# A change to a kernel

A Trainium2 kernel in Tile. Each change is traced through the code before it is run; then its result is given, and at the end why.

## The inputs

From the reference program:

~~~python
D_MODEL = 1024
BATCH = 1
SEQ = 512
DEPTH = 2
N_EVEN = (DEPTH + 1) // 2
N_ODD = DEPTH // 2
BLOCK = 128
D_FF = 2816
EPS = 1e-6
SB_HEADS = 8
SB_HEAD_DIM = 64
SB_WIDTH = SB_HEADS * SB_HEAD_DIM
SG_GROUPS = 8
SG_GROUP_DIM = 64
SG_WIDTH = SG_GROUPS * SG_GROUP_DIM
SG_CHUNK = 128
EVEN_IN = 3 * SB_WIDTH + 2 * SG_WIDTH
EVEN_MIX = SB_WIDTH + SG_WIDTH
MLA_HEADS = 16
MLA_NOPE = 64
MLA_ROPE = 32
MLA_QK = MLA_NOPE + MLA_ROPE
MLA_V = 64
MLA_Q_LORA = 512
MLA_KV_LORA = 256
MLA_IN = MLA_Q_LORA + MLA_KV_LORA + MLA_ROPE
MLA_MIX = MLA_HEADS * MLA_V
ROPE_THETA = 10000.0
MEM_TOKENS = 256
MEM_HEADS = 4
MEM_HEAD_DIM = D_MODEL // MEM_HEADS
kernel_name = 'hybrid_sb_gmlp_mla_macaron_trunk'
~~~

The reference program's inputs, by name, type and shape:

~~~text
x: float32 [1, 512, 1024]
mem: float32 [1, 256, 1024]
positions: int32 [1, 512]
ffn_pre_norm: float32 [2, 1024]
ffn_pre_w_gu: float32 [2, 1024, 5632]
ffn_pre_w_down: float32 [2, 2816, 1024]
mix_norm: float32 [2, 1024]
sbg_w_in: float32 [1, 1024, 2560]
sgu_ln_gain: float32 [1, 512]
sgu_ln_bias: float32 [1, 512]
sgu_w: float32 [1, 8, 128, 128]
sgu_b: float32 [1, 8, 128]
sbg_w_out: float32 [1, 1024, 1024]
mla_w_in: float32 [1, 1024, 800]
mla_q_lora_gain: float32 [1, 512]
mla_kv_lora_gain: float32 [1, 256]
mla_w_uq: float32 [1, 512, 1536]
mla_w_ukv: float32 [1, 256, 2048]
mla_q_gain: float32 [1, 96]
mla_k_gain: float32 [1, 96]
mla_w_out: float32 [1, 1024, 1024]
xmem_norm: float32 [2, 1024]
xmem_mem_norm: float32 [2, 1024]
xmem_wq: float32 [2, 1024, 1024]
xmem_wkv: float32 [2, 1024, 2048]
xmem_q_gain: float32 [2, 256]
xmem_k_gain: float32 [2, 256]
xmem_wo: float32 [2, 1024, 1024]
ffn_post_norm: float32 [2, 1024]
ffn_post_w_gu: float32 [2, 1024, 5632]
ffn_post_w_down: float32 [2, 2816, 1024]
~~~

## The kernel

This version passes the check below. Parts that the changes do not touch are left out, as marked.

~~~python
from contextlib import ExitStack
import concourse.bass as bass
import concourse.tile as tile
from concourse import mybir
from concourse.masks import make_identity
F32 = mybir.dt.float32
F32R = mybir.dt.float32r
I32 = mybir.dt.int32
AF = mybir.ActivationFunctionType
ALU = mybir.AluOpType
AX = mybir.AxisListType
P = 128
D = 1024
S = 512
KT = D // P
NT = S // P
FF = 2816
NFF = FF // P
EPS = 1e-6
M = 256
MT = M // P
class Trunk:
    def __init__(self, ctx, tc, a, stop=None):
# ... lines 24 to 27 left out
        self.cp = e(tc.tile_pool(name="const", bufs=1))
        self.xp = e(tc.tile_pool(name="xres", bufs=1))
        self.wr = e(tc.tile_pool(name="wraw", bufs=3))
        self.ws = e(tc.tile_pool(name="wsplit", bufs=4))
        self.hp = e(tc.tile_pool(name="hsplit", bufs=1))
        self.sp = e(tc.tile_pool(name="small", bufs=2))
        self.pA = e(tc.tile_pool(name="psA", bufs=2, space=bass.MemoryType.PSUM))
        self.constants()
    def queued(self):
        return self.tc.issue_after(self.pe.ins)
    def nm(self, s):
        self.uid += 1
        return f"{s}_{self.uid}"
    def t(self, pool, shape, tag, dt=F32, bufs=None):
        kw = {} if bufs is None else {"bufs": bufs}
        return pool.tile(shape, dt, tag=tag, name=self.nm(tag), **kw)
    def constants(self):
# ... lines 45 to 49 left out
        nc.scalar.dma_start(out=self.gc, in_=a["gcols"])
        self.first = self.first_gran(a["w_gu0"][0]) if self.stop in (None, 1) else None
        for f in range(2 if self.first else 0, KT):
            nc.sync.dma_start(out=self.x[f], in_=a["xT"][f])
        ps = self.psA()
        for _ in range(7):
            nc.tensor.matmul(ps[:, 0:P], lhsT=self.ones, rhs=self.ones, start=True, stop=True)
        self.ident = self.t(cp, [P, P], "ident")
        make_identity(nc, self.ident)
        self.rbc = self.t(cp, [P, S], "rbc")
    def split(self, hi, lo, src, eng_hi="act", eng_lo="dve"):
        nc = self.nc
        if eng_hi == "act":
            nc.scalar.copy(out=hi, in_=src)
        else:
            nc.vector.tensor_copy(out=hi, in_=src)
        e = nc.vector if eng_lo == "dve" else nc.gpsimd
        e.tensor_tensor(out=lo, in0=src, in1=hi.bitcast(F32), op=ALU.subtract)
    def first_gran(self, src):
        nc = self.nc
        raw = self.t(self.wr, [P, KT * P], "wr")
        hi = self.t(self.ws, [P, KT * P], "wh", F32R)
        lo = self.t(self.ws, [P, KT * P], "wl", F32R)
        parts = (slice(0, 2 * P), slice(2 * P, KT * P))
        nc.sync.dma_start(out=raw[:, parts[0]], in_=src[:, parts[0]])
        for f in range(2):
            nc.sync.dma_start(out=self.x[f], in_=self.a["xT"][f])
        nc.sync.dma_start(out=raw[:, parts[1]], in_=src[:, parts[1]])
        def split(i):
            self.split(hi[:, parts[i]], lo[:, parts[i]], raw[:, parts[i]])
        r = lambda z: z.rearrange("p (k c) -> p k c", k=KT)
        return r(hi), r(lo), split
    def gran(self, src, kt, cols, lo="pool"):
        nc = self.nc
        raw = self.t(self.wr, [P, kt * cols], "wr")
        nc.sync.dma_start(out=raw, in_=src)
        hi = self.t(self.ws, [P, kt * cols], "wh", F32R)
        lo_ = self.t(self.ws, [P, kt * cols], "wl", F32R)
        nc.scalar.copy(out=hi, in_=raw)
        e = nc.vector if lo == "dve" else nc.gpsimd
        n = kt * cols
        for c in ((slice(0, n // 2), slice(n // 2, n)) if lo == "pool" else (slice(0, n),)):
            e.tensor_tensor(out=lo_[:, c], in0=raw[:, c], in1=hi[:, c].bitcast(F32), op=ALU.subtract)
        r = lambda z: z.rearrange("p (k c) -> p k c", k=kt)
        return r(hi), r(lo_)
    def mm3(self, out, A, B, start, stop):
        mm = self.nc.tensor.matmul
        mm(out, lhsT=A[0], rhs=B[0], start=start, stop=False, skip_group_check=True)
        mm(out, lhsT=A[0], rhs=B[1], start=False, stop=False, skip_group_check=True)
        self.pe = mm(out, lhsT=A[1], rhs=B[0], start=False, stop=stop, skip_group_check=True)
    def rsqrt(self, ssq, n, scale, eps, shape=None):
        sp = self.sp
        v = self.t(sp, [P, n], "rs_v", bufs=3)
        y = self.t(sp, [P, n], "rs_y", bufs=3)
        u = self.t(sp, [P, n], "rs_u", bufs=2)
        self.rsqrt_into(y, v, u, ssq, scale, eps)
        return y
    def rsqrt_into(self, y, v, u, ssq, scale, eps):
        nc = self.nc
        nc.vector.tensor_scalar(out=v, in0=ssq, scalar1=scale, scalar2=eps, op0=ALU.mult, op1=ALU.add)
        nc.vector.tensor_scalar(out=y.bitcast(I32), in0=v.bitcast(I32), scalar1=-0.5, scalar2=float(0x5F3759DF),
                                op0=ALU.mult, op1=ALU.add)
        for _ in range(3):
            nc.vector.tensor_tensor(out=u, in0=y, in1=y, op=ALU.mult)
            nc.vector.scalar_tensor_tensor(out=u, in0=u, scalar=-0.5, in1=v, op0=ALU.mult, op1=ALU.mult)
            nc.vector.scalar_tensor_tensor(out=y, in0=u, scalar=1.5, in1=y, op0=ALU.add, op1=ALU.mult)
    def prep(self, g, f):
        nc = self.nc
        if f == 0:
            self.hh, self.hl = [], []
        hh = self.t(self.hp, [P, S], f"hh{f}", F32R)
        hl = self.t(self.hp, [P, S], f"hl{f}", F32R)
        col = self.gc[:, g, f:f + 1]
        nc.scalar.activation(out=hh, in_=self.x[f], func=AF.Copy, scale=col)
        nc.vector.scalar_tensor_tensor(out=hl, in0=self.x[f], scalar=col, in1=hh.bitcast(F32),
                                       op0=ALU.mult, op1=ALU.subtract)
        self.hh.append(hh)
        self.hl.append(hl)
    def squares(self, f):
        nc = self.nc
        if f == 0:
            self.sqs = self.t(self.sp, [P, S], "sqs", bufs=1)
            nc.scalar.activation(out=self.sqs, in_=self.x[f], func=AF.Square)
        else:
            q = self.t(self.sp, [P, S], "sq", bufs=2)
            nc.scalar.activation(out=q, in_=self.x[f], func=AF.Square)
            nc.vector.tensor_tensor(out=self.sqs, in0=self.sqs, in1=q, op=ALU.add)
    def stats(self, pp, tag, bufs=None, bc=False):
        nc = self.nc
        ps = self.t(pp, [P, S], tag, bufs=bufs)
        for t in range(NT):
            nc.tensor.matmul(ps[:, t:t + 1], lhsT=self.sqs[:, t * P:(t + 1) * P], rhs=self.ones[:, 0:1],
                             start=(t == 0), stop=(t == NT - 1), skip_group_check=True)
        y = self.rsqrt(ps[:, 0:NT], NT, 1.0 / D, EPS)
        self.rc = self.t(self.sp, [P, NT], "rc", bufs=2)
# ... lines 145 to 151 left out
    def stats_rows(self, pp, tag, bufs=None):
        nc = self.nc
        ps = self.t(pp, [P, S], tag, bufs=bufs)
        self.pe = nc.tensor.matmul(ps, lhsT=self.ones, rhs=self.sqs, start=True, stop=True)
        v = self.t(self.sp, [P, S], "sq", bufs=2)
        u = self.t(self.sp, [P, S], "sq", bufs=2)
        self.rsqrt_into(self.rbc, v, u, ps, 1.0 / D, EPS)
    def spread(self, pp, tag, bufs=None):
        nc, dg = self.nc, self.dg
        ps = self.t(pp, [P, S], tag, bufs=bufs)
        for t in range(NT):
            self.pe = nc.tensor.matmul(ps[:, t * P:(t + 1) * P], lhsT=self.ones, rhs=dg[:, t, :],
                                       start=(t == 0), stop=(t == NT - 1), skip_group_check=True)
        nc.scalar.copy(out=self.rbc, in_=ps)
    def psA(self, shape=None):
        return self.t(self.pA, shape or [P, S], "A")
    @staticmethod
    def run_all(steps):
        for _ in steps:
            pass
    def out_half(self, ps, w, src, kh, first, last=False):
        wh, wl = self.gran(w, 4, 256)
        for m in range(2):
            for k in range(4):
                c = slice(m * P, (m + 1) * P)
                self.mm3(ps[m], (wh[:, k, c], wl[:, k, c]), src[4 * kh + k], first and k == 0, last and k == 3)
                yield
    def out_proj(self, pp, tag, w, src, order, g, begun=None):
        nc = self.nc
        for mp in range(4):
            ps = begun.get(mp) if begun else None
            if ps is None:
                ps = [self.psA() if mp in (0, 3) else self.t(pp, [P, S], tag) for _ in range(2)]
            added = bool(begun) and mp in begun and begun[mp] is None
            if not (begun and mp in begun):
                self.run_all(self.out_half(ps, w[mp * 2 + order[0]], src, order[0], True))
            self.run_all(self.out_half(ps, w[mp * 2 + order[1]], src, order[1], added, True))
            for m in range(2):
                f = mp * 2 + m
                nc.vector.tensor_tensor(out=self.x[f], in0=self.x[f], in1=ps[m], op=ALU.add)
                self.prep(g, f)
            for m in range(2):
                self.squares(mp * 2 + m)
    def ffn(self, w_gu, w_dn, g_next, out=None):
        nc, tc = self.nc, self.tc
        with tc.tile_pool(name=self.nm("ffn"), bufs=1) as fp, \
                tc.tile_pool(name=self.nm("ffps"), bufs=5, space=bass.MemoryType.PSUM) as pp:
            H = NFF // 2
            s0 = 3 if self.first else 0
            todo = []
            def gated(j, pg, pu):
                t1 = self.t(fp, [P, S], "t1", bufs=2)
                t2 = self.t(fp, [P, S], "t2", bufs=2)
                nc.vector.tensor_tensor(out=t1, in0=pg, in1=self.rbc, op=ALU.mult)
                nc.scalar.activation(out=t1, in_=t1, func=AF.Silu)
                nc.vector.tensor_tensor(out=t2, in0=pu, in1=self.rbc, op=ALU.mult)
                nc.vector.tensor_tensor(out=t2, in0=t2, in1=t1, op=ALU.mult)
                ah = self.t(fp, [P, S], f"ah{j}", F32R)
                al = self.t(fp, [P, S], f"al{j}", F32R)
                self.split(ah, al, t2, "act", "dve")
                return ah, al
            for half in range(2):
                acts = []
                for j in range(H):
                    jj = half * H + j
                    pg, pu = [self.psA() if self.first else self.t(pp, [P, S], "mm") for _ in range(2)]
                    for ps, w in ((pg, w_gu[jj]), (pu, w_gu[NFF + jj])):
                        wh, wl = self.first[:2] if self.first else self.gran(w, KT, P)
                        self.first = None
                        for k in range(KT):
                            self.mm3(ps, (wh[:, k, :], wl[:, k, :]), (self.hh[k], self.hl[k]), k == 0, k == KT - 1)
                        n = 2 * jj + (ps is pu)
                        if n == s0:
                            with self.queued():
                                self.stats_rows(pp, "st", 1)
                    todo.append((j, pg, pu))
                    if 2 * jj > s0 or s0 == 0:
                        for z in todo:
                            acts.append(gated(*z))
                        todo = []
                for m in range(KT):
                    ps = self.psA()
                    for k0, nk in ((0, 6), (6, 5)):
                        wh, wl = self.gran(w_dn[half * KT + m, :, k0 * P:(k0 + nk) * P], nk, P)
                        for k in range(nk):
                            self.mm3(ps, (wh[:, k, :], wl[:, k, :]), acts[k0 + k], k0 + k == 0, k0 + k == H - 1)
                    nc.vector.scalar_tensor_tensor(out=self.x[m], in0=ps, scalar=0.5, in1=self.x[m],
                                                   op0=ALU.mult, op1=ALU.add)
                    if half == 1:
                        if g_next is not None:
                            self.prep(g_next, m)
                            self.squares(m)
                        if out is not None:
                            nc.sync.dma_start(out=out[m], in_=self.x[m])
    def tok_rows(self, ps, grans, n, by_tile):
        gs = []
        def part(q, t):
            (wh, wl), k0, nk = gs[q]
            c = slice(t * P, (t + 1) * P)
            for k in range(nk):
                kk = k0 + k
                self.mm3(ps[t]()[:, 0:n], (self.hh[kk][:, c], self.hl[kk][:, c]), (wh[:, k, :], wl[:, k, :]),
                         kk == 0, kk == KT - 1)
        k0 = 0
        for src, nk in grans:
            gs.append((self.gran(src, nk, n), k0, nk))
            k0 += nk
            if not by_tile:
                for t in range(NT):
                    part(len(gs) - 1, t)
        if by_tile:
            for t in range(NT):
                for q in range(len(gs)):
                    part(q, t)
                yield t
        else:
            yield from range(NT)
    def banks(self, pp, kinds):
        def one(kind):
            z = []
            def get():
                if not z:
                    z.append(self.psA() if kind == "A" else self.t(pp, [P, S], "mm", bufs=4))
                return z[0]
            return get
        return [one(k) for k in kinds]
    def even(self):
        nc, tc, a = self.nc, self.tc, self.a
        with ExitStack() as outer:
            op = outer.enter_context(tc.tile_pool(name="evo", bufs=1))
            og = [(self.t(op, [P, S], f"ogh{f}", F32R), self.t(op, [P, S], f"ogl{f}", F32R)) for f in range(4)]
            ob = [(self.t(op, [P, S], f"obh{f}", F32R), self.t(op, [P, S], f"obl{f}", F32R)) for f in range(4)]
            v = self.t(op, [P, NT, 512], "v")
            with tc.tile_pool(name="sgu", bufs=1) as p, \
                    tc.tile_pool(name="sgups", bufs=1, space=bass.MemoryType.PSUM) as pp:
                self.sgu(p, pp, v, og)
            with tc.tile_pool(name="sb", bufs=1) as p, \
                    tc.tile_pool(name="sbps", bufs=5, space=bass.MemoryType.PSUM) as pp:
                begun = self.stick(p, pp, v, ob, ob + og)
                self.out_proj(pp, "z", a["sbg_w_out"], ob + og, (1, 0), 4, begun)
    def sgu(self, p, pp, v, og):
        nc, a = self.nc, self.a
        w = a["sbg_w_zv"]
        lg = self.t(p, [P, 512], "lg")
        lb = self.t(p, [P, 512], "lb")
        sb = self.t(p, [P, 8], "sgub")
        wt = self.t(p, [P, 8, P], "sguw")
        for dst, src in ((lg, "sgu_lg"), (lb, "sgu_lb"), (sb, "sgu_b"), (wt, "sgu_wT")):
            nc.sync.dma_start(out=dst, in_=a[src])
        nc.gpsimd.affine_select(out=wt, in_=wt, pattern=[[0, 8], [1, P]], compare_op=ALU.is_ge, fill=0.0, base=0,
                                channel_multiplier=-1)
        wth = self.t(p, [P, 8, P], "sguwh", F32R)
        wtl = self.t(p, [P, 8, P], "sguwl", F32R)
        self.split(wth, wtl, wt, "act", "pool")
        g = self.t(p, [P, NT, 512], "g")
        u = self.t(p, [P, NT, 512], "u")
        st = self.t(p, [P, NT, 6], "bnst")
        mv = self.t(p, [P, NT, 2], "bnmv")
        gh = self.t(p, [P, NT, 512], "gh", F32R)
        gl = self.t(p, [P, NT, 512], "gl", F32R)
        for p0, (dst, kinds) in enumerate(((g, "mmmm"), (u, "AAmm"))):
            ps = self.banks(pp, kinds)
            for t in self.tok_rows(ps, [(w[p0 * 4 + q], 2) for q in range(4)], 512, dst is u):
                if dst is g and t == 0:
                    self.stats(pp, "tp", 2, True)
                if dst is u and t == 1:
                    with self.queued():
                        self.spread(pp, "tp", 2)
                self.last_act = nc.scalar.activation(out=dst[:, t, :], in_=ps[t](), func=AF.Gelu_apprx_tanh,
                                                     scale=self.rc[:, t:t + 1])
            if dst is g:
                for t in range(NT):
                    nc.vector.bn_stats(out=st[:, t, :], in_=g[:, t, :])
                    nc.vector.bn_aggr(out=mv[:, t, :], in_=st[:, t, :])
                rs = self.rsqrt(mv[:, :, 1], NT, 1.0, EPS)
                for t in range(NT):
                    nc.vector.tensor_scalar(out=g[:, t, :], in0=g[:, t, :], scalar1=mv[:, t, 0:1],
                                            scalar2=rs[:, t:t + 1], op0=ALU.subtract, op1=ALU.mult)
                    nc.vector.tensor_tensor(out=g[:, t, :], in0=g[:, t, :], in1=lg, op=ALU.mult)
                    nc.vector.tensor_tensor(out=g[:, t, :], in0=g[:, t, :], in1=lb, op=ALU.add)
                    self.split(gh[:, t, :], gl[:, t, :], g[:, t, :], "act", "dve")
        ps = self.banks(pp, "mmAA")
        for t in self.tok_rows(ps, [(w[8 + q], 2) for q in range(4)], 512, True):
            nc.scalar.activation(out=v[:, t, :], in_=ps[t](), func=AF.Copy, scale=self.rc[:, t:t + 1])
        for k in range(8):
            ps = self.t(pp, [P, NT, 64], "tp", bufs=2)
            c = slice(k * 64, (k + 1) * 64)
            self.mm3(ps, (wth[:, k, :], wtl[:, k, :]), (gh[:, :, c], gl[:, :, c]), True, True)
            nc.vector.scalar_tensor_tensor(out=u[:, :, c], in0=ps, scalar=sb[:, k:k + 1], in1=u[:, :, c],
                                           op0=ALU.add, op1=ALU.mult)
        for f in range(4):
            ps = self.t(pp, [P, S], "tp", bufs=2)
            for t in range(NT):
                nc.tensor.transpose(out=ps[:, t * P:(t + 1) * P], in_=u[:, t, f * P:(f + 1) * P], identity=self.ident)
            self.split(*og[f], ps, "act", "dve")
    def stick(self, p, pp, v, ob, src):
        nc, a = self.nc, self.a
        AT = {1: (0, 0), 3: (0, 384), 2: (1, 0), 0: (2, 0)}
        BLK = ((1, 3), (2,), (0,))
        UW = (512, 256, 512)
        W = tuple(S - j * P for j in range(NT))
        negU = self.t(p, [P, P], "negU", F32R)
        negO = self.t(p, [P, P], "negO", F32R)
        one = self.t(p, [P, P], "negt")
        nc.vector.memset(one, -1.0)
        nc.vector.tensor_copy(out=negO, in_=one)
        nc.gpsimd.affine_select(out=negU, in_=one, pattern=[[-1, P]], compare_op=ALU.is_ge, fill=0.0, base=0,
                                channel_multiplier=1)
        neg = self.t(p, [P, P], "sneg")
        nc.gpsimd.memset(neg, 0.0)
        nc.gpsimd.affine_select(out=neg, in_=neg, pattern=[[1, P]], compare_op=ALU.is_gt, fill=-1e30, base=0,
                                channel_multiplier=-1)
        def strict(z, u):
            d = z.rearrange("p (b c) -> p b c", c=P)
            d = d[:, 0:4:3, :] if u == 0 else d[:, 0:1, :]
            nc.vector.tensor_tensor(out=d, in0=d, in1=neg[:, None, :].to_broadcast(list(d.shape)), op=ALU.add)
        def proj(qk, pr, s):
            ps = self.psA()
            wh, wl = self.gran(a["sbg_w_qk"][s * 4 + pr], KT, P, lo="dve")
            for k in range(KT):
                self.mm3(ps, (wh[:, k, :], wl[:, k, :]), (self.hh[k], self.hl[k]), k == 0, k == KT - 1)
                if k < KT - 1:
                    yield
            tmp = self.t(p, [P, S], "qkt", bufs=2)
            nc.vector.scalar_tensor_tensor(out=tmp, in0=ps, scalar=0.125 if s == 0 else 1.0, in1=self.rbc,
                                           op0=ALU.mult, op1=ALU.mult)
            hi = self.t(p, [P, S], f"qkh{s}", F32R, bufs=2)
            lo = self.t(p, [P, S], f"qkl{s}", F32R, bufs=2)
            self.split(hi, lo, tmp, "act", "dve")
            qk.append((hi, lo))
            yield
        qk = [[] for _ in range(4)]
        begun = {}
        def filler():
            for pr in range(1, 4):
                for s in range(2):
                    yield from proj(qk[pr], pr, s)
            for mp in range(2):
                begun[mp] = [self.psA() if mp == 0 else self.t(pp, [P, S], "z") for _ in range(2)]
                yield from self.out_half(begun[mp], a["sbg_w_out"][mp * 2 + 1], src, 1, True)
        fill = filler()
        def take(n):
            for _ in range(n):
                next(fill, None)
        def scores(h):
            q, k_ = qk[h // 2]
            r = slice(h % 2 * 64, h % 2 * 64 + 64)
            st = []
            for u in range(3):
                z = self.t(pp, [P, S], "z")
                n = UW[u]
                for i, j in enumerate(BLK[u]):
                    c = slice(j * P, (j + 1) * P)
                    o = AT[j][1]
                    self.mm3(z[:, o:o + W[j]], (k_[0][r, c], k_[1][r, c]), (q[0][r, j * P:], q[1][r, j * P:]),
                             i == 0, False)
                x1 = self.t(p, [P, n], f"t1{u}", bufs=2)
                x2 = self.t(p, [P, n], f"t2{u}", bufs=3)
                xh = self.t(p, [P, n], f"th{u}", F32R, bufs=2)
                xl = self.t(p, [P, n], f"tl{u}", F32R, bufs=2)
                z = z[:, 0:n]
                strict(z, u)
                nc.scalar.activation(out=x1, in_=z, func=AF.Abs)
                nc.scalar.activation(out=x1, in_=x1, func=AF.Exp, scale=-1.0)
                nc.scalar.activation(out=x1, in_=x1, func=AF.Ln, bias=1.0)
                nc.vector.scalar_tensor_tensor(out=x2, in0=z, scalar=0.0, in1=x1, op0=ALU.max, op1=ALU.add)
                self.split(xh, xl, x2, "dve", "dve")
                st.append((z, x2, (xh, xl)))
            return st
        def weights(st):
            for u in range(3):
                z, x2, _ = st[u]
                todo = [(j, jj) for j in BLK[u] for jj in range(j, NT)]
                for i, (j, jj) in enumerate(todo):
                    src, so = AT[jj]
                    o = AT[j][1] + (jj - j) * P
                    for e in range(2):
                        nc.tensor.matmul(z[:, o:o + W[jj]], lhsT=negU if jj == j else negO,
                                         rhs=st[src][2][e][:, so:so + W[jj]], start=False,
                                         stop=(i == len(todo) - 1 and e == 1), skip_group_check=True)
                nc.scalar.activation(out=x2, in_=z, func=AF.Exp)
        def values(pr, sts):
            av = self.t(pp, [P, S], "av", bufs=1)
            for j in range(NT):
                u, o = AT[j]
                for i, st in enumerate(sts):
                    h = 2 * pr + i
                    nc.tensor.matmul(av[i * 64:i * 64 + 64, j * P:], lhsT=v[:, j, h * 64:(h + 1) * 64],
                                     rhs=st[u][1][:, o:o + W[j]], start=(j == 0), stop=(j == NT - 1),
                                     skip_group_check=True)
            self.split(*ob[pr], av, "act", "dve")
        with self.tc.issue_after(self.last_act.ins):
            nc.scalar.preload_act_table_set("natural_log_exp_and_others")
        for s in range(2):
            self.run_all(proj(qk[0], 0, s))
        take(2)
        old = []
        for h in range(8):
            st = scores(h)
            take(4)
            if len(old) == 2:
                values(h // 2 - 1, old)
                old = []
            take(4)
            weights(st)
            old.append(st)
        values(3, old)
        self.run_all(fill)
        return begun
    def rope_tables(self, p, op):
        nc, a = self.nc, self.a
        n = NT * 16
        T = lambda tag: self.t(p, [P, n], tag)
        pos = self.t(p, [P, NT], "posi", I32)
        inv = self.t(p, [P, 16], "invf")
        rg = self.t(p, [P, 4, 16], "rgain")
        for dst, src in ((pos, "pos"), (inv, "inv_freq"), (rg, "rope_gain")):
            nc.sync.dma_start(out=dst, in_=a[src])
        pf = self.t(p, [P, NT], "posf")
        nc.vector.tensor_copy(out=pf, in_=pos)
        r = T("ang")
        for t in range(NT):
            nc.vector.tensor_scalar(out=r[:, t * 16:(t + 1) * 16], in0=inv, scalar1=pf[:, t:t + 1], scalar2=None,
                                    op0=ALU.mult)
        ts, stt = nc.vector.tensor_scalar, nc.vector.scalar_tensor_tensor
        tmp = T("rtmp")
        def digit(out, src, unit):
            m = 1.5 * 2.0 ** 23 * unit
            ts(out=out, in0=src, scalar1=m, scalar2=None, op0=ALU.add)
            ts(out=out, in0=out, scalar1=-m, scalar2=None, op0=ALU.add)
        C = (6.283203125, -1.7814338207244873e-05, -3.4824552130885422e-09)
        k, kh, km, kl = T("rk0"), T("rkh"), T("rkm"), T("rkl")
        def sub(c, d):
            stt(out=r, in0=d, scalar=-C[c], in1=r, op0=ALU.mult, op1=ALU.add)
        ts(out=k, in0=r, scalar1=0.15915494309189535, scalar2=None, op0=ALU.mult)
        digit(kh, k, 2.0 ** 24)
        stt(out=tmp, in0=kh, scalar=-1.0, in1=k, op0=ALU.mult, op1=ALU.add)
        digit(km, tmp, 2.0 ** 12)
        stt(out=tmp, in0=km, scalar=-1.0, in1=tmp, op0=ALU.mult, op1=ALU.add)
        digit(kl, tmp, 1.0)
        for c, d in ((0, kh), (0, km), (1, kh), (0, kl), (1, km), (1, kl), (2, kh), (2, km), (2, kl)):
            sub(c, d)
        ts(out=k, in0=r, scalar1=0.15915494309189535, scalar2=None, op0=ALU.mult)
        digit(kl, k, 1.0)
        for c in range(3):
            sub(c, kl)
        ts(out=r, in0=r, scalar1=3.1415925, scalar2=-3.1415925, op0=ALU.min, op1=ALU.max)
        ab = T("rab")
        stt(out=ab, in0=r, scalar=-1.0, in1=r, op0=ALU.mult, op1=ALU.max)
        ts(out=ab, in0=ab, scalar1=-1.0, scalar2=1.5707963267948966, op0=ALU.mult, op1=ALU.add)
        sin, cos = T("rsin"), T("rcos")
        nc.scalar.activation(out=sin, in_=r, func=AF.Sin)
        nc.scalar.activation(out=cos, in_=ab, func=AF.Sin)
        out = []
        for w in range(2):
            tb = {}
            for nm, half, tri in (("c1", 0, cos), ("s2", 1, sin), ("s1", 0, sin), ("c2", 1, cos)):
                z = self.t(op, [P, NT, 16], f"rt{w}{nm}")
                for t in range(NT):
                    nc.vector.tensor_tensor(out=z[:, t, :], in0=tri[:, t * 16:(t + 1) * 16], in1=rg[:, 2 * w + half, :],
                                            op=ALU.mult)
                tb[nm] = z
            out.append(tb)
        return out
    def mla(self):
        nc, tc, a = self.nc, self.tc, self.a
        H = 16
        with ExitStack() as outer:
            op = outer.enter_context(tc.tile_pool(name="mlo", bufs=1))
            with tc.tile_pool(name="rope", bufs=1) as p:
                tq, tk = self.rope_tables(p, op)
            lg = self.t(op, [P, 6], "lorag")
            gk2 = self.t(op, [96, 2], "gqk2")
            for dst, src in ((lg, "lora_gain"), (gk2, "qk_gain")):
                nc.sync.dma_start(out=dst, in_=a[src])
            gqk = self.t(op, [96, 1], "gqk1")
            nc.vector.tensor_tensor(out=gqk, in0=gk2[:, 0:1], in1=gk2[:, 1:2], op=ALU.mult)
# ... lines 529 to 539 left out
            with tc.tile_pool(name="mli", bufs=1) as p, \
                    tc.tile_pool(name="mlips", bufs=4, space=bass.MemoryType.PSUM) as pp:
                self.mla_in(p, pp, cT, krr, skr, lg, tk)
            o = []
            with tc.tile_pool(name="mlal", bufs=1) as pl, tc.tile_pool(name="mla", bufs=1) as p, \
                    tc.tile_pool(name="mlaps", bufs=1, space=bass.MemoryType.PSUM) as pp:
                self.mla_attn(p, pl, pp, cT, krr, skr, gqk, (idr, negr), tq, o)
            with tc.tile_pool(name="mlops", bufs=4, space=bass.MemoryType.PSUM) as pp:
                self.out_proj(pp, "mm", a["mla_w_out"], o, (0, 1), 5, {mp: None for mp in range(4)})
    def lora(self, p, pp, c, n, ss, cT, lg, j0):
        nc = self.nc
# ... lines 551 to 553 left out
        for f in range(n // P):
            ps = self.t(pp, [P, S], "tp", bufs=2)
            for t in range(NT):
                nc.tensor.transpose(out=ps[:, t * P:(t + 1) * P], in_=c[:, t, f * P:(f + 1) * P], identity=self.ident)
            hi, lo = cT[j0 + f]
            col = lg[:, j0 + f:j0 + f + 1]
# ... lines 560 to 562 left out
    def mla_in(self, p, pp, cT, krr, skr, lg, tk):
# ... lines 564 to 571 left out
        ps = self.banks(pp, "mmmm")
        for t in self.tok_rows(ps, [(w[q], 2) for q in range(4)], 512, False):
            if t == 0:
                self.stats(pp, "tp", 2)
# ... lines 576 to 578 left out
        ps = self.banks(pp, "AAmm")
        kv = self.tok_rows(ps, [(a["mla_w_inkv"][:, k0 * 288:(k0 + nk) * 288], nk)
                                for k0, nk in ((0, 3), (3, 3), (6, 2))], 288, True)
        for t in kv:
            r = self.rc[:, t:t + 1]
# ... lines 584 to 591 left out
        tm = self.t(p, [P, NT, 16], "krt")
        for o, (x, y, op) in enumerate((("c1", "s2", ALU.subtract), ("s1", "c2", ALU.add))):
            oo = krr[:, :, o * 16:(o + 1) * 16]
            nc.vector.tensor_tensor(out=oo, in0=kr[:, :, 0:16], in1=tk[x], op=ALU.mult)
            nc.vector.tensor_tensor(out=tm, in0=kr[:, :, 16:32], in1=tk[y], op=ALU.mult)
            nc.vector.tensor_tensor(out=oo, in0=oo, in1=tm, op=op)
    def mla_attn(self, p, pl, pp, cT, krr, skr, gqk, neg, tq, o):
        nc, a = self.nc, self.a
        G = 4
        LEAD2 = 14
        FILL = [(0, 1, 1)] + [(1, 0, 1)] * 8 + [(2, 0, 2)] * 8
        tt, ts = nc.vector.tensor_tensor, nc.vector.tensor_scalar
        def norms(st):
            ss = st["ss"]
            tt(out=ss[:, 0], in0=ss[:, 0], in1=skr[:, :, None].to_broadcast([P, NT, G]), op=ALU.add)
            y = self.rsqrt(ss.rearrange("p w t g -> p (w t g)"), 2 * NT * G, 1.0 / 96, EPS)
            return y.rearrange("p (w t g) -> p w t g", t=NT, g=G)
        def normed(n):
            g, h = divmod(n, G)
            st = gs[g]
            eng = nc.vector if g == 0 else nc.gpsimd
            ks, y = st["ks"], st["y"]
            by = lambda d: y[:, :, h, None].to_broadcast([P, NT, d])
            eng.tensor_tensor(out=ks[:, :, h, 0:64], in0=ks[:, :, h, 0:64], in1=by(64), op=ALU.mult)
            eng.tensor_tensor(out=ks[:, :, h, 64:96], in0=krr, in1=by(32), op=ALU.mult)
            nc.gpsimd.tensor_tensor(out=st["qs"][:, :, h], in0=st["qs"][:, :, h],
                                    in1=st["s"][:, :, h, None].to_broadcast([P, NT, 96]), op=ALU.mult)
        def proj_kv(st, g, t):
            if t == 0:
                st["wkv"] = self.gran(a["mla_w_ukv"][g], 2, 512, lo="dve" if g < 2 else "pool")
                st["v"] = self.t(p, [P, NT, G, 64], "vs", bufs=3)
                st["ks"] = self.t(p, [P, NT, G, 96], "ks", bufs=2)
            cs = slice(t * P, (t + 1) * P)
            ps = self.psA()
            wh, wl = st["wkv"]
            for k in range(2):
                self.mm3(ps, (cT[4 + k][0][:, cs], cT[4 + k][1][:, cs]), (wh[:, k, :], wl[:, k, :]), k == 0, k == 1)
            z = ps.rearrange("p (g d) -> p g d", g=G)
            nc.scalar.copy(out=st["ks"][:, t, :, 0:64], in_=z[:, :, 0:64])
            nc.scalar.copy(out=st["v"][:, t], in_=z[:, :, 64:128])
            s2 = self.t(self.sp, [P, S], "sq", bufs=2).rearrange("p (g d) -> p g d", g=G)[:, :, 0:64]
            nc.scalar.activation(out=s2, in_=z[:, :, 0:64], func=AF.Square)
            nc.vector.tensor_reduce(out=st["ss"][:, 0, t, :], in_=s2, axis=AX.X, op=ALU.add)
            if t < NT - 1:
                return
# ... lines 637 to 644 left out
        def proj_q(st, g, t):
            if t == 0:
                st["wq"] = [self.gran(a["mla_w_uq"][2 * g + i], 2, 384, lo="dve" if g < 2 else "pool") for i in range(2)]
                st["qs"] = self.t(p, [P, NT, G, 96], "qs", bufs=2)
                st["ss"] = self.t(p, [P, 2, NT, G], "ssqk", bufs=2)
            cs = slice(t * P, (t + 1) * P)
            qs = st["qs"]
            ps = self.psA()
            for k in range(4):
                wh, wl = st["wq"][k // 2]
                self.mm3(ps[:, 0:384], (cT[k][0][:, cs], cT[k][1][:, cs]), (wh[:, k % 2, :], wl[:, k % 2, :]),
                         k == 0, k == 3)
            nc.scalar.copy(out=qs[:, t].rearrange("p g d -> p (g d)"), in_=ps[:, 0:384])
            s1 = self.t(self.sp, [P, S], "sq", bufs=2).rearrange("p (g d) -> p g d", g=G)[:, :, 0:96]
            nc.scalar.activation(out=s1, in_=ps[:, 0:384].rearrange("p (g d) -> p g d", g=G), func=AF.Square)
            nc.vector.tensor_reduce(out=st["ss"][:, 1, t, :], in_=s1, axis=AX.X, op=ALU.add)
            if t < NT - 1:
                return
# ... lines 663 to 670 left out
            rt(out=w[2], in0=q2, in1=bc(tq["c2"]), op=ALU.mult)
            rt(out=q2, in0=w[1], in1=w[2], op=ALU.add)
        def turn(st, h):
            r = []
            for src, nm in ((st["qs"], "q"), (st["ks"], "k")):
                ps = self.t(pp, [P, S], "z", bufs=5)
                for t in range(NT):
                    self.pe = nc.tensor.transpose(out=ps[0:96, t * P:(t + 1) * P], in_=src[:, t, h, :], identity=self.ident)
                hi = self.t(p, [96, S], f"{nm}Th", F32R, bufs=3)
                lo = self.t(p, [96, S], f"{nm}Tl", F32R, bufs=3)
                z = ps[0:96, :]
                if nm == "q":
                    self.split(hi, lo, z, "act", "dve")
                else:
                    nc.scalar.activation(out=hi, in_=z, func=AF.Copy, scale=gqk)
                    nc.vector.scalar_tensor_tensor(out=lo, in0=z, scalar=gqk, in1=hi.bitcast(F32), op0=ALU.mult,
                                                   op1=ALU.subtract)
                r.append((hi, lo))
            return r
        one = self.t(self.sp, [P, S], "sq", bufs=2)[0:16].rearrange("p (t i c) -> p t i c", i=2, c=64)
# ... lines 691 to 696 left out
        QA = {3: (0, 0), 2: (1, 0), 0: (1, 384), 1: (2, 0)}
        KA = {0: (0, 0), 1: (1, 0), 3: (1, 384), 2: (2, 0)}
        gs = [{} for _ in range(4)]
        def filler():
            for g in range(G):
                for t in range(NT):
                    proj_q(gs[g], g, t)
                    yield
                for t in range(NT):
                    proj_kv(gs[g], g, t)
                    yield
        def first_half():
            for mp in range(4):
                ps = [self.psA() for _ in range(2)]
                for i, _ in enumerate(self.out_half(ps, a["mla_w_out"][mp * 2], o, 0, True, True)):
                    if i % 4 == 3:
                        f = 2 * mp + i // 4
                        tt(out=self.x[f], in0=self.x[f], in1=ps[i // 4], op=ALU.add)
                    yield
        def both():
            yield from filler()
            yield from first_half()
        fill = both()
        def take(n, queue=True):
            for _ in range(n):
                if queue:
                    with self.queued():
                        next(fill, None)
                else:
                    next(fill, None)
        def scores(n, qk):
            g, h = divmod(n, G)
            (qh, ql), (kh, kl) = qk
            pb = []
            nm = self.t(p, [P, NT], "anm", bufs=2)
            if n % 2 == 0:
                self.sums = self.t(p, [P, 2, NT], "asm", bufs=2)
            sm = self.sums[:, n % 2]
            for u, blks in enumerate(((3,), (2, 0), (1,))):
                z = self.t(pp, [P, S], "z", bufs=5)
                for x, i in enumerate(blks):
                    c0 = QA[i][1]
                    wd = (i + 1) * P
                    c = slice(i * P, wd)
                    self.mm3(z[:, c0:c0 + wd], (qh[:, c], ql[:, c]), (kh[:, 0:wd], kl[:, 0:wd]), x == 0, False)
                n_ = len(blks)
                d0 = QA[blks[0]][1] + blks[0] * P
                d = z[:, d0:d0 + n_ * P].rearrange("p (b c) -> p b c", c=P)
                self.pe = nc.tensor.matmul(d, lhsT=neg[0], rhs=neg[1][:, None, :].to_broadcast([P, n_, P]), start=False,
                                           stop=True, skip_group_check=True)
                pt = self.t(pl, [P, 512 if u < 2 else 256], f"pb{u}", bufs=2)
                for i in blks:
                    c0 = QA[i][1]
                    wd = (i + 1) * P
                    nc.vector.tensor_reduce(out=nm[:, i:i + 1], in_=z[:, c0:c0 + wd], axis=AX.X, op=ALU.max, negate=True)
                for i in blks:
                    c0 = QA[i][1]
                    wd = (i + 1) * P
                    nc.scalar.activation(out=pt[:, c0:c0 + wd], in_=z[:, c0:c0 + wd], func=AF.Exp,
                                         bias=nm[:, i:i + 1], accum_out=sm[:, i:i + 1])
                pb.append(pt)
            return pb
        def weights(pb, wT, units):
            for u in units:
                blks = ((0,), (1, 3), (2,))[u]
                ps = self.t(pp, [P, S], "z", bufs=5)
                for j in blks:
                    c0 = KA[j][1]
                    for i in range(j, NT):
                        uu, q0 = QA[i]
                        self.pe = nc.tensor.transpose(out=ps[:, c0 + (i - j) * P:c0 + (i - j + 1) * P],
                                                      in_=pb[uu][:, q0 + j * P:q0 + (j + 1) * P], identity=self.ident)
                wd = 512 if u < 2 else 256
                w = self.t(pl, [P, wd], f"wT{u}", bufs=2)
                if u == 0:
                    nc.scalar.copy(out=w, in_=ps[:, 0:wd])
                else:
                    nc.vector.tensor_copy(out=w, in_=ps[:, 0:wd])
                wT.append(w)
        def inverse(sm):
# ... lines 777 to 787 left out
            def spread():
                for t in range(NT):
                    self.pe = nc.tensor.matmul(ps[:, t * P:(t + 1) * P], lhsT=sel[:, t], rhs=rT, start=(t == 0),
                                               stop=(t == NT - 1), skip_group_check=True)
                nc.scalar.copy(out=rb, in_=ps)
                return rb
            return spread
        def values(n, wTs, rb):
            g, h = divmod(n, G)
            av = self.t(pp, [P, S], "av", bufs=1)
            for j in range(NT):
                u, c0 = KA[j]
                wd = S - j * P
                for i, wT in enumerate(wTs):
                    self.pe = nc.tensor.matmul(av[i * 64:i * 64 + 64, j * P:], lhsT=gs[g]["v"][:, j, h + i, :],
                                               rhs=wT[u][:, c0:c0 + wd], start=(j == 0), stop=(j == NT - 1),
                                               skip_group_check=True)
            f = n // 2
            hi = self.t(self.hp, [P, S], f"hh{f}", F32R)
            lo = self.t(self.hp, [P, S], f"hl{f}", F32R)
            w = self.t(self.sp, [P, NT, P], "dg", bufs=1).rearrange("p t c -> p (t c)")
            tt(out=w, in0=av, in1=rb, op=ALU.mult)
            self.split(hi, lo, w, "act", "dve")
            o.append((hi, lo))
        take(LEAD2, False)
        def ahead(n):
            if n < 15:
                normed(n + 1)
            with self.queued():
                return turn(gs[n // G], n % G)
        qk = [turn(gs[0], 0), turn(gs[0], 1)]
# ... lines 819 to 849 left out
    def xmem(self, l):
        nc, tc, a = self.nc, self.tc, self.a
        with ExitStack() as outer:
            e = outer.enter_context
            op = e(tc.tile_pool(name=self.nm("xo"), bufs=1))
# ... lines 855 to 857 left out
            V = [(self.t(op, [P, MT, 256], f"vh{h}", F32R), self.t(op, [P, MT, 256], f"vl{h}", F32R)) for h in range(4)]
# ... lines 859 to 862 left out
            with tc.tile_pool(name=self.nm("xkv"), bufs=1) as p, \
                    tc.tile_pool(name=self.nm("xkvps"), bufs=3, space=bass.MemoryType.PSUM) as pp:
                self.memkv(p, pp, l, kT, V, gqk)
            with tc.tile_pool(name=self.nm("xat"), bufs=1) as p, \
                    tc.tile_pool(name=self.nm("xatps"), bufs=6, space=bass.MemoryType.PSUM) as pp:
# ... lines 868 to 934 left out
                def fin(tk=tk, h=2 * c + i):
                    for d in range(2):
                        pt = self.t(pp, [P, S], "at", bufs=2)
                        for m in range(MT):
                            nc.tensor.transpose(out=pt[:, m * P:(m + 1) * P], in_=tk[:, m, d * P:(d + 1) * P],
                                                identity=self.ident)
                        hi, lo = kT[h][d]
                        col = gqk[:, d:d + 1]
                        nc.scalar.activation(out=hi, in_=pt[:, 0:M], func=AF.Copy, scale=col)
                        nc.vector.scalar_tensor_tensor(out=lo, in0=pt[:, 0:M], scalar=col, in1=hi.bitcast(F32),
                                                       op0=ALU.mult, op1=ALU.subtract)
# ... lines 946 to 948 left out
        def proj(h, d):
            ps = self.psA()
            wh, wl = self.gran(a["xmem_wq"][l, 2 * h + d], KT, P)
            for k in range(KT):
                self.mm3(ps, (wh[:, k, :], wl[:, k, :]), (self.hh[k], self.hl[k]), k == 0, k == KT - 1)
            hi = self.t(p, [P, S], f"qh{d}", F32R, bufs=2)
            lo = self.t(p, [P, S], f"ql{d}", F32R, bufs=2)
            self.split(hi, lo, ps, "act", "dve")
            sq = self.t(p, [P, S], f"qs{d}")
            nc.scalar.activation(out=sq, in_=ps, func=AF.Square)
            return (hi, lo), sq
# ... lines 960 to 1014 left out
    def dump(self):
        for f in range(KT):
            self.nc.sync.dma_start(out=self.a["out"][f], in_=self.x[f])
# ... lines 1018 to 1036 left out
def build(tc, a, stop=None):
    with ExitStack() as ctx:
        Trunk(ctx, tc, a, stop).run()
def _layouts(i):
    import numpy as np
    A = lambda z: np.ascontiguousarray(z)
    def grans(w, nk, nc):
        K, N = w.shape
        r = w.reshape(K // (P * nk), nk, P, N // nc, nc)
        return A(r.transpose(3, 0, 2, 1, 4).reshape(-1, P, nk * nc))
    def cols(v):
        return v.reshape(-1, P).T
# ... lines 1049 to 1088 left out
def kernel(**inputs):
# ... lines 1090 to 1094 left out
    a = {k: nc.dram_tensor(f"in_{k}", v.shape, mybir.dt.from_np(v.dtype), kind="ExternalInput").ap()
         for k, v in arrays.items()}
    a["out"] = nc.dram_tensor("out", (KT, P, S), F32, kind="ExternalOutput").ap()
# ... lines 1098 to 1102 left out
~~~

## The check

Each version is built for the chip and then run in the instruction-level simulator with its race detector on. The run must end, and the outputs must be finite and agree with the reference within bounds. A version can fail by a data race, a semaphore race, a deadlock, NaN or inf, wrong values, a read of memory that it has not written, or a refusal by the build. The simulator fills memory that was never written with NaN and refuses most reads of bytes that still belong to an earlier tile. Tile gives a tile its slot at its first write; tiles of one tag take their slots in the order in which the code first writes them, while other ready work may be reordered; a deadlock over slots is found when the kernel is built.

## Change 1, to the kernel above

~~~diff
--- before.py
+++ after.py
@@ -346,9 +346,8 @@
             self.split(*og[f], ps, "act", "dve")
     def stick(self, p, pp, v, ob, src):
         nc, a = self.nc, self.a
-        AT = {1: (0, 0), 3: (0, 384), 2: (1, 0), 0: (2, 0)}
-        BLK = ((1, 3), (2,), (0,))
-        UW = (512, 256, 512)
+        UNITS = (((0, 1, 0), (0, 3, 384)), ((1, 1, 0), (1, 3, 384)), ((0, 2, 0), (1, 2, 256)), ((1, 0, 0),), ((0, 0, 0),))
+        AT = {(i, j): (u, o) for u, blks in enumerate(UNITS) for i, j, o in blks}
         W = tuple(S - j * P for j in range(NT))
         negU = self.t(p, [P, P], "negU", F32R)
         negO = self.t(p, [P, P], "negO", F32R)
@@ -363,7 +362,7 @@
                                 channel_multiplier=-1)
         def strict(z, u):
             d = z.rearrange("p (b c) -> p b c", c=P)
-            d = d[:, 0:4:3, :] if u == 0 else d[:, 0:1, :]
+            d = d[:, 0:4:3] if u < 2 else d[:, 0:4:2] if u == 2 else d[:, 0:1]
             nc.vector.tensor_tensor(out=d, in0=d, in1=neg[:, None, :].to_broadcast(list(d.shape)), op=ALU.add)
         def proj(qk, pr, s):
             ps = self.psA()
@@ -386,55 +385,62 @@
             for pr in range(1, 4):
                 for s in range(2):
                     yield from proj(qk[pr], pr, s)
-            for mp in range(2):
-                begun[mp] = [self.psA() if mp == 0 else self.t(pp, [P, S], "z") for _ in range(2)]
-                yield from self.out_half(begun[mp], a["sbg_w_out"][mp * 2 + 1], src, 1, True)
+            for mp in range(4):
+                ps = [self.psA() for _ in range(2)]
+                for i, _ in enumerate(self.out_half(ps, a["sbg_w_out"][mp * 2 + 1], src, 1, True, True)):
+                    if i % 4 == 3:
+                        f = 2 * mp + i // 4
+                        nc.vector.tensor_tensor(out=self.x[f], in0=self.x[f], in1=ps[i // 4], op=ALU.add)
+                    yield
+                begun[mp] = None
         fill = filler()
         def take(n):
             for _ in range(n):
                 next(fill, None)
-        def scores(h):
-            q, k_ = qk[h // 2]
-            r = slice(h % 2 * 64, h % 2 * 64 + 64)
+        def scores(pr):
+            q, k_ = qk[pr]
+            z = [self.t(pp, [P, S], "z") for _ in UNITS]
+            def block(i, j):
+                u, o = AT[i, j]
+                r, c = slice(i * 64, i * 64 + 64), slice(j * P, (j + 1) * P)
+                for n, (e, f) in enumerate(((0, 0), (0, 1), (1, 0))):
+                    nc.tensor.matmul(z[u][:, o:o + W[j]], lhsT=k_[e][r, c], rhs=q[f][r, j * P:],
+                                     start=(n == 0 and (i, j, o) == UNITS[u][0]), stop=False, skip_group_check=True)
+                    yield
+            for x, y in (((0, 1), (1, 1)), ((0, 3), (1, 3)), ((0, 2), (1, 0)), ((0, 0), (1, 2))):
+                for _ in zip(block(*x), block(*y)):
+                    pass
             st = []
-            for u in range(3):
-                z = self.t(pp, [P, S], "z")
-                n = UW[u]
-                for i, j in enumerate(BLK[u]):
-                    c = slice(j * P, (j + 1) * P)
-                    o = AT[j][1]
-                    self.mm3(z[:, o:o + W[j]], (k_[0][r, c], k_[1][r, c]), (q[0][r, j * P:], q[1][r, j * P:]),
-                             i == 0, False)
-                x1 = self.t(p, [P, n], f"t1{u}", bufs=2)
-                x2 = self.t(p, [P, n], f"t2{u}", bufs=3)
-                xh = self.t(p, [P, n], f"th{u}", F32R, bufs=2)
-                xl = self.t(p, [P, n], f"tl{u}", F32R, bufs=2)
-                z = z[:, 0:n]
-                strict(z, u)
-                nc.scalar.activation(out=x1, in_=z, func=AF.Abs)
+            for u in range(5):
+                x1 = self.t(p, [P, S], "t1", bufs=3)
+                x2 = self.t(p, [P, S], f"t2{u}", bufs=2)
+                xh = self.t(p, [P, S], f"th{u}", F32R)
+                xl = self.t(p, [P, S], f"tl{u}", F32R)
+                strict(z[u], u)
+                nc.scalar.activation(out=x1, in_=z[u], func=AF.Abs)
                 nc.scalar.activation(out=x1, in_=x1, func=AF.Exp, scale=-1.0)
                 nc.scalar.activation(out=x1, in_=x1, func=AF.Ln, bias=1.0)
-                nc.vector.scalar_tensor_tensor(out=x2, in0=z, scalar=0.0, in1=x1, op0=ALU.max, op1=ALU.add)
+                nc.vector.scalar_tensor_tensor(out=x2, in0=z[u], scalar=0.0, in1=x1, op0=ALU.max, op1=ALU.add)
                 self.split(xh, xl, x2, "dve", "dve")
-                st.append((z, x2, (xh, xl)))
+                st.append((z[u], x2, (xh, xl)))
             return st
         def weights(st):
-            for u in range(3):
+            for u in range(5):
                 z, x2, _ = st[u]
-                todo = [(j, jj) for j in BLK[u] for jj in range(j, NT)]
-                for i, (j, jj) in enumerate(todo):
-                    src, so = AT[jj]
-                    o = AT[j][1] + (jj - j) * P
+                todo = [(i, j, o, jj) for i, j, o in UNITS[u] for jj in range(j, NT)]
+                for n, (i, j, o, jj) in enumerate(todo):
+                    src, so = AT[i, jj]
+                    o += (jj - j) * P
                     for e in range(2):
                         nc.tensor.matmul(z[:, o:o + W[jj]], lhsT=negU if jj == j else negO,
                                          rhs=st[src][2][e][:, so:so + W[jj]], start=False,
-                                         stop=(i == len(todo) - 1 and e == 1), skip_group_check=True)
+                                         stop=(n == len(todo) - 1 and e == 1), skip_group_check=True)
                 nc.scalar.activation(out=x2, in_=z, func=AF.Exp)
-        def values(pr, sts):
+        def values(pr, st):
             av = self.t(pp, [P, S], "av", bufs=1)
             for j in range(NT):
-                u, o = AT[j]
-                for i, st in enumerate(sts):
+                for i in range(2):
+                    u, o = AT[i, j]
                     h = 2 * pr + i
                     nc.tensor.matmul(av[i * 64:i * 64 + 64, j * P:], lhsT=v[:, j, h * 64:(h + 1) * 64],
                                      rhs=st[u][1][:, o:o + W[j]], start=(j == 0), stop=(j == NT - 1),
@@ -444,17 +450,16 @@
             nc.scalar.preload_act_table_set("natural_log_exp_and_others")
         for s in range(2):
             self.run_all(proj(qk[0], 0, s))
-        take(2)
-        old = []
-        for h in range(8):
-            st = scores(h)
+        old = None
+        for pr in range(4):
+            st = scores(pr)
+            take(8)
+            if old:
+                values(pr - 1, old)
+            take(8)
+            weights(st)
             take(4)
-            if len(old) == 2:
-                values(h // 2 - 1, old)
-                old = []
-            take(4)
-            weights(st)
-            old.append(st)
+            old = st
         values(3, old)
         self.run_all(fill)
         return begun
~~~

### Trace

1. The hunks, in order.
- H1: the per-head layout becomes `UNITS`, five banks per head pair; `AT` is keyed by (head i, key block j).
- H2: `strict` selects other 128-column blocks per unit.
- H3: `filler` runs four finished half projections into pairs of "A" tiles, adds them into `self.x[f]` and sets `begun[mp] = None`.
- H4: `scores(pr)` takes five "z" tiles and issues matmuls from two zipped generators. SBUF tags become "t1" (3 slots), `t2{u}` (2), `th{u}` and `tl{u}` (1), all [P, 512].
- H5: `weights` and `values` use the new `AT`.
- H6: the loop runs over four pairs with `take(8)`, `take(8)`, `take(4)`.

2. Layout. W = (512, 384, 256, 128).
- Units 0 and 1 hold j=1 at 0:384 and j=3 at 384:512.
- Unit 2 holds (0,2) at 0:256 and (1,2) at 256:512.
- Units 3 and 4 hold (1,0) and (0,0) at 0:512.
- All 512 columns of each bank are written before `strict` and `Abs` read them.
- Diagonals sit at the first 128 columns of each block: chunks 0 and 3 (`0:4:3`), chunks 0 and 2 (`0:4:2`), chunk 0. H2 matches.

3. Does `zip` cut the second generator short? `block` yields after each of its three matmuls. `zip` draws x then y three times, giving six matmuls. On the fourth draw x is exhausted and y has already issued its third. Every block gets all three products.

4. Start flags, in issue order. The Trainium skill, "TensorE: Matmul & The Clock Gate", states that matmuls start and end in program order.
- Pair 1: (0,1) starts bank 0, (1,1) starts bank 1.
- Pair 2: (0,3) and (1,3) have no start and overwrite columns 384:512, whose bits pair 1 cleared.
- Pair 3: (0,2) starts bank 2, (1,0) starts bank 3.
- Pair 4: (0,0) starts bank 4; (1,2) lands in 256:512 of bank 2 with clear bits.
- Each bank gets one start, on its first matmul. Accumulation is sound.

5. Row tiles. `r = slice(i * 64, i * 64 + 64)` puts head 0 on partitions 0:64 and head 1 on 64:128, two row tiles. Each output covers all 128 partitions. The Trainium skill, "PSUM — Partial Sum Buffer", says different row tiles may not write one bank at once and that software must synchronise them. Does any bank receive both?
- Banks 0 and 4 receive only row tile 0; banks 1 and 3 only row tile 64.
- Bank 2 receives (0,2) from row tile 0 and (1,2) from row tile 64.
- The TensorE order is x3.0, y3.0, x3.1, y3.1, x3.2 (bank 2, tile 0), y3.2 (bank 3, tile 64), x4.0 (bank 4, tile 0), y4.0 (bank 2, tile 64).

6. What separates x3.2 from y4.0? Two matmuls lie between them, both 512 wide: y3.2 on row tile 64 and x4.0 on row tile 0.
- x4.0 follows x3.2 on the same rows and y4.0 issues after x4.0, so the arrangement looks built to leave a gap.
- The gap is queue order only. Here both write the single tile `z[2]`.
- A wait on y4.0 for something else does not help. `z[2]` already has its slot from x3.0, and the operands `k_`, `q` come from `proj`, earlier than x3.2.
- x4.0 waits for a free "z" slot, released by the previous pair's last Exp, which says nothing about x3.2 completing.
- Ending in program order means x3.2 ends before y4.0 ends, not before y4.0 begins. No printed line makes y4.0 wait for the completion of x3.2.
- In the earlier version each score tile of tag "z" belonged to one head, so its score matmuls came from one row tile. This hazard is new and occurs in all four pairs, first at pr=0.
- Doubt remains: a detector may credit the intervening x4.0 on the same row tile as ordering. The Trainium skill does not say.

7. Filler timing. `proj` yields 7+1 = 8 times, six projections give 48 yields, and the four halves give 32.
- `scores(1)` comes after 20 yields; qk[1] is complete at 16.
- `scores(2)` comes at 40 and needs 32; `scores(3)` comes at 60 and needs 48.
- 4 × 20 = 80 = 48 + 32. `run_all(fill)` executes the last `begun[3] = None`.
- The halves read `src[4 + k]`, the `og` tiles written in `sgu`.

8. Output projection. `out_half(..., 1, True, True)` starts at k=0 and stops at k=3 per m; i=3 adds `ps[0]` to x[2mp], i=7 adds `ps[1]` to x[2mp+1]. In `out_proj`, `begun.get(mp)` is None, fresh tiles are taken, `added` is True, the first half is skipped, and `w[mp*2 + 0]` with `order[1] = 0` starts a new group over `ob`. Each x[f] receives both halves once. `hh` and `hl` are separate tiles, so the early adds do not disturb `proj`.

9. PSUM slots. "A" 2, "z" 5, "av" 1 make 8 banks. `scores` holds all five "z" until the Exp instructions in `weights`, which are written before the next `scores`. The filler uses "A" only, each tile freed by its own VectorE read. `out_proj` takes "z" after `weights(3)`. There is no cycle.

10. SBUF slots.
- `t2{u}` of pair pr-1 is read by `values(pr - 1)`, written after `scores(pr)`: two are live, with two slots. Pair pr+1 writes after that read.
- `th{u}` and `tl{u}` have one slot, read by `weights(pr)` before `scores(pr+1)`.
- "t1" is freed by its unit's `scalar_tensor_tensor`.

11. Space, per partition. Old tags: t1 10 KiB, t2 15, th 10, tl 10, total 45. New: 6 + 20 + 10 + 10 = 46 KiB. Growth is 1 KiB. `__init__`, `constants` and `stats` are partly left out, so the total cannot be formed.

12. `weights` and `values`. For unit 2, (1,2): jj=2 writes 256:512 from unit 2 offset 256; jj=3 writes 384:512 from `AT[1,3]` = unit 1 offset 384. For unit 4: jj=1,2,3 write from 128, 256, 384 with widths 384, 256, 128, all ending at 512. These use all 128 rows. `values` keeps its two quadrant groups with one start each and reads the matching head's block.

13. Weighing. Indices, flags, slots and projection sums close. The open fault is bank 2: two row tiles write `z[2]` with queue order alone between x3.2 and y4.0, in every pair. A refusal for 1 KiB more SBUF would come earlier but is unsupported by the printed lines. The forecast is a PSUM bank conflict reported in the first `scores`, with a real chance that the intervening matmuls are accepted as ordering and the version passes.

Verdict before the run: it fails with a data race (chance of passing: 42 in 100).

### Result

The version failed with a data race.

~~~text
PsumBankConflict: PSUM bank conflict (core 0): PE WRITE(z_562_3336) and the earlier PE WRITE(z_562_3336) both use PSUM bank 5, partitions 0-31, and nothing orders them: the earlier instruction is PE instruction #2000 and engine PE is only synchronized with PE instructions through #1976. PSUM collision: two Tensor Engine matmuls from different row tiles (stationary operands at SBUF partitions 0 and 64, tiling mode 64x128) write the same PSUM bank quadrant (partitions 0-127 and 0-127) without ordering. The PE array runs different row tiles of one tiling mode concurrently; on trn2 this is NRT error 1004 (PSUM_COLLISION) at 4 or more fp32 columns per matmul and silently wrong sums at 1-2 columns.
Prior Instruction I-3355 :  PE Matmult out=[dt.float32@z_562_3336_set:[[512, 128], [1, 256]]] in=[dt.float32r@qkh0_551_3293_set+256:[[512, 64], [1, 256]], dt.float32r@qkl1_559_3331_set+256:[[512, 64], [1, 128]]] start_tensor_calc=False stop_tensor_calc=False tile_size=(64, 128) tile_position=(0, 0) 
Current Instruction I-3358 :  PE Matmult out=[dt.float32@z_562_3336_set+256:[[512, 128], [1, 256]]] in=[dt.float32r@qkh0_551_3293_set+33024:[[512, 64], [1, 256]], dt.float32r@qkh1_558_3330_set+33024:[[512, 64], [1, 128]]] start_tensor_calc=False stop_tensor_calc=False tile_size=(64, 128) tile_position=(64, 0) 
~~~

## Trying a fix

Steps 5 and 6 found this. I-3355 is the third matmul of block (0,2), K rows 0:64; I-3358 is the first of (1,2), rows 64:128, both into `z[2]`, here z_562_3336. PE #2000 is synchronized only through #1976. A cross-engine wait must separate the blocks.

~~~diff
--- before.py
+++ after.py
@@ -363,5 +363,5 @@
         def strict(z, u):
             d = z.rearrange("p (b c) -> p b c", c=P)
-            d = d[:, 0:4:3] if u < 2 else d[:, 0:4:2] if u == 2 else d[:, 0:1]
+            d = d[:, 0:4:3] if u < 2 else d[:, 2:3] if u == 2 else d[:, 0:1]
             nc.vector.tensor_tensor(out=d, in0=d, in1=neg[:, None, :].to_broadcast(list(d.shape)), op=ALU.add)
         def proj(qk, pr, s):
@@ -409,4 +409,6 @@
                     yield
             for x, y in (((0, 1), (1, 1)), ((0, 3), (1, 3)), ((0, 2), (1, 0)), ((0, 0), (1, 2))):
+                if x == (0, 0):
+                    strict(z[2], 3)
                 for _ in zip(block(*x), block(*y)):
                     pass
~~~

The mask add on columns 0:128 of `z[2]` now waits for all three (0,2) products, and the first (1,2) matmul waits for that VectorE access because it shares the bank. The later call masks only chunk 2, so each diagonal is masked once. Five banks remain. The risk is that Tile omits the wait for disjoint columns, or that a hidden fault appears; the bank rule makes the first unlikely. Chance of passing: 86 in 100.

The patched version passed the check.

The pass confirms that the split mask add supplies the missing order; the patched version was not run on a chip. It cures the fault. It leaves the four zipped pairs in place and adds a VectorE instruction per head pair. The cause misreads one number: the message says "the earlier instruction is PE instruction #2000", so #2000 is I-3355, and it is engine PE that is synchronized only through #1976. Nor must the order come from a cross-engine wait: a PSUM tile of its own for each row tile would also remove the fault, though all 8 banks are already in use here.

## Why change 1 failed

The Trainium skill, "PSUM — Partial Sum Buffer", gives the rule: different row tiles may not access one bank at once, and software must synchronise them. Disjoint columns give no protection. In the earlier kernel each score tile served one head and so received its score matmuls from one row tile.

On a chip an actual overlap of these 256-column writes raises error 1004; whether the two intervening matmuls prevent overlap in practice is not run.

The trace in hindsight. Steps 5 and 6 decided it, and they hold. The tile names `qkh1_558`, `qkl1_559` and `z_562` run on directly from the first projections, which fits the claim "first at pr=0".

The result settles the doubt in step 6, repeated in step 13: the detector does not credit the intervening x4.0 as ordering. It also settles step 11, which could not form the SBUF total because of left-out lines: the build accepted the growth from 45 to 46 KiB. The build also found no deadlock over the slots of steps 9 and 10.

The failing run stopped in the first `scores`. The patched version ran to the end with the same layout, start flags, filler counts and output projection, so its pass bears out the values that steps 7, 8 and 12 lead to. Of step 2 it changes only how unit 2 is masked: chunk 0 between the two blocks, chunk 2 afterwards.

To carry over. When a change packs outputs of matmuls on different row tiles (here operands starting at partition 0 and at 64) into shared PSUM tiles, list the row tile of every writer per tile. Two row tiles of one tiling mode in one bank quadrant need separate tiles, or a wait or an explicit drain between them; disjoint columns and a few matmuls of spacing do not order them.
